# A change to a kernel

A Trainium2 kernel in Tile. Each change is traced through the code before it is run; then its result is given, and at the end why.

## The inputs

From the reference program:

~~~python
D_MODEL = 1024
BATCH = 1
SEQ = 1024
DEPTH = 1
DEC_BATCH = 8
DEC_SEQ = 1
PAST_LEN = 4096
PAGE_SIZE = 128
MIX_WIDTH = D_MODEL
MLA_HEADS = 8
MLA_HEAD_DIM = 64
ROPE_DIM = 32
KV_LORA = D_MODEL // 4
ATTN_WIDTH = MLA_HEADS * MLA_HEAD_DIM
CONV_CH = MIX_WIDTH - ATTN_WIDTH
CONV_K = 31
CONV_STATE = CONV_K - 1
MEM_TOKENS = 256
MEM_HEADS = 4
MEM_HEAD_DIM = D_MODEL // MEM_HEADS
D_FF = 4 * D_MODEL
Q_BLOCK = 128
ROPE_BASE = 10000.0
LN_EPS = 1e-5
ALPHA = (2.0 * DEPTH) ** 0.25
BETA = (8.0 * DEPTH) ** -0.25
Q_COLS = MLA_HEADS * (MLA_HEAD_DIM + ROPE_DIM)
IN_COLS = Q_COLS + KV_LORA + ROPE_DIM + 2 * CONV_CH
MLA_SCALE = (MLA_HEAD_DIM + ROPE_DIM) ** -0.5
MEM_SCALE = MEM_HEAD_DIM ** -0.5
kernel_name = 'hymba_mla_conformer_deepnorm_decoder_step'
_first_inputs = setup_inputs
_narrow_inputs = setup_inputs
~~~

The reference program's inputs, by name, type and shape:

~~~text
x_prompt: float32 [1, 1024, 1024]
x_sample: float32 [8, 1, 1024]
cache_ckv: float32 [1, 320, 128, 256]
cache_krope: float32 [1, 320, 128, 32]
state_conv: float32 [1, 8, 30, 512]
cache_mem_k: float32 [1, 8, 256, 4, 256]
cache_mem_v: float32 [1, 8, 256, 4, 256]
page_table: int32 [8, 32]
mem_prompt: float32 [1, 256, 1024]
w_in: float32 [1, 1024, 2080]
kv_norm_g: float32 [1, 256]
w_uk: float32 [1, 256, 8, 64]
w_uv: float32 [1, 256, 8, 64]
conv_w: float32 [1, 31, 512]
conv_b: float32 [1, 512]
conv_ln_g: float32 [1, 512]
conv_ln_b: float32 [1, 512]
w_o: float32 [1, 1024, 1024]
ln1_g: float32 [1, 1024]
ln1_b: float32 [1, 1024]
w_xq: float32 [1, 1024, 1024]
w_xk: float32 [1, 1024, 1024]
w_xv: float32 [1, 1024, 1024]
w_xo: float32 [1, 1024, 1024]
ln2_g: float32 [1, 1024]
ln2_b: float32 [1, 1024]
w_up: float32 [1, 1024, 4096]
w_down: float32 [1, 4096, 1024]
ln3_g: float32 [1, 1024]
ln3_b: float32 [1, 1024]
~~~

## The kernel

This version passes the check below. Parts that the changes do not touch are left out, as marked.

~~~python
from contextlib import ExitStack
import numpy as np
import concourse.bass as bass
import concourse.tile as tile
from concourse import bass_isa, mybir
from concourse._compat import with_exitstack
F32 = mybir.dt.float32
F32R = mybir.dt.float32r
BF16 = mybir.dt.bfloat16
I32 = mybir.dt.int32
AF = mybir.ActivationFunctionType
ALU = mybir.AluOpType
AX = mybir.AxisListType
PSUM = bass.MemoryType.PSUM
DRAM = bass.MemoryType.DRAM
P = 128
D = 1024
KD = D // P
S = 1024
NTL = S // P
DB = 8
NT = S + DB
CH = NT // 3
H = 8
HD = 64
RD = 32
QD = HD + RD
LAT = 256
CC = 512
NCT = CC // P
CK = 31
MT = 256
MH = 4
MHD = 256
FF = 4096
NF = FF // P
PAST = 4096
PAGE = 128
NPG = PAST // PAGE
NTOK = PAST // P
Q_COLS = H * QD
C0 = Q_COLS
G0 = Q_COLS + LAT + RD
EPS = 1e-5
ALPHA = 2.0 ** 0.25
MLA_SCALE = float(QD) ** -0.5
MEM_SCALE = float(MHD) ** -0.5
POOL_SHARE = (512, 512, 256, 256)
CLNB = 1
VRB = 3
VHB = 3
VLB = 3
SVE = ("pv", "pv", "pv", "pv")
VPER = {2: 2, 3: 2}
MIDN = 2
KWB = 3
KNB = 1
XHE = "aa"
XLE = "vp"
XBUF = 3
CLB = 3
NPRE = 3
PTB = 3
PRB = 3
MLAG = 2
MKB = 6
PX = 0
PW = 0
WHE = "papapapa"
WLE = "vvvvvvvv"
ORD4 = (0, 1, 2, 3, 4, 5, 6, 7, 8)
ORD7 = (0, 1, 2, 3, 8, 4, 5, 6, 7)
L3 = ((0, 512, "v"), (512, 768, "pp"), (768, 1024, "vv"))
LAST = (0, 256, 512, 768, 896, 1032)
KPRI = 0
SPRI = -50
VPRI = 0
WPRI = 0
CPRI = 0
CLNS = 6
CLNO = 2
def host_constants():
    half = RD // 2
    inv = np.exp(np.float32(-np.log(10000.0)) * np.arange(half, dtype=np.float32) / np.float32(half)).astype(np.float32)
    pos = np.concatenate([np.arange(S), [PAST]]).astype(np.float32)
    ang = pos[:, None] * inv[None, :]
    cos, sin = np.cos(ang).astype(np.float32), np.sin(ang).astype(np.float32)
    cos2 = np.concatenate([cos, cos], axis=1)
    sin2 = np.concatenate([-sin, sin], axis=1)
    rope = np.zeros((P, NTL + 1, 2, RD), np.float32)
    for i in range(NTL):
        rope[:, i, 0] = cos2[i * P:(i + 1) * P]
        rope[:, i, 1] = sin2[i * P:(i + 1) * P]
    rope[:, NTL, 0] = cos2[S]
    rope[:, NTL, 1] = sin2[S]
    ident = np.eye(P, dtype=np.float32)
    r = np.arange(P)
    mask = np.where(r[None, :] <= r[:, None], 0.0, -1e30).astype(np.float32)
    summ = np.zeros((P, 64), np.float32)
    for a in range(P):
        summ[a, (a // 16) * 8 + a % 8] = 1.0
    sel = np.zeros((DB, DB, P), np.float32)
    for b in range(DB):
        sel[b, b] = 1.0
    pexp = np.zeros((NPG, P), np.float32)
    for p in range(P):
        pexp[p // 4, p] = 1.0
    poff = np.zeros((P, 5), np.float32)
    for c in range(4):
        poff[:, c] = (r % 4) * 4 + c
    poff[:, 4] = r % 4
    return {
        "k_rope": rope.reshape(P, -1), "k_ident": ident, "k_mask": mask, "k_summ": summ,
        "k_sel": sel.reshape(DB, -1), "k_pexp": pexp, "k_poff": poff,
    }
@with_exitstack
def decoder_step(ctx: ExitStack, tc: tile.TileContext, I: dict, O: dict):
    nc = tc.nc
    V, A, G, T = nc.vector, nc.scalar, nc.gpsimd, nc.tensor
    def pool(name, bufs=1, side="left", space=None):
        kw = {"space": space} if space is not None else {"side": side}
        kw["reuse_waits"] = "tile"
        return tc.tile_pool(name=name, bufs=bufs, **kw)
    bank_pool = ctx.enter_context(pool("banks", space=PSUM))
    bank_order = list(range(8))
    class Banks:
        def __init__(self, **counts):
            free = list(bank_order)
            self.of = {tag: [free.pop(0) for _ in range(n)] for tag, n in counts.items()}
        def tile(self, shape, dtype, tag, name):
            b = self.of[tag].pop(0)
            self.of[tag].append(b)
            bank_order.remove(b)
            bank_order.append(b)
            return bank_pool.tile(shape, dtype, tag=f"bank{b}", bufs=1, name=name)
    def ff(ap):
        return ap.bitcast(F32)
    def cast(eng, dst, src):
        if eng == "a":
            return A.copy(dst, src)
        if eng == "v":
            return V.tensor_copy(dst, src)
        return G.tensor_scalar(dst, src, 1.0, 1.0, op0=ALU.mult, op1=ALU.mult)
    def lows(eng, dst, src, hi):
        return (V if eng == "v" else G).tensor_tensor(dst, src, ff(hi), op=ALU.subtract)
    def split(hi, lo, src, he="a", le="v"):
        return {he: cast(he, hi, src), le: lows(le, lo, src, hi)}
    def mm3(out, lh, ll, rh, rl, start, stop):
        T.matmul(out, lh, rh, start=start, stop=False)
        T.matmul(out, lh, rl, start=False, stop=False)
        T.matmul(out, ll, rh, start=False, stop=stop)
    kp = ctx.enter_context(pool("const"))
    ident = kp.tile([P, P], F32, name="ident")
    nc.sync.dma_start(ident, I["k_ident"])
    identb = kp.tile([P, P], BF16, name="identb")
    V.tensor_copy(identb, ident)
    mhalf = kp.tile([P, 1], F32, name="mhalf")
    G.memset(mhalf, -0.5)
    cvec = kp.tile([P, 3, NCT], F32, name="cvec")
    convw = kp.tile([P, NCT, CK], F32, name="convw")
    idx = kp.tile([P, DB, 5], I32, name="idx")
    qs = kp.tile([DB, Q_COLS], F32, name="qs")
    cs = kp.tile([DB, LAT + RD], F32, name="cs")
    mp = ctx.enter_context(pool("mix"))
    mix = mp.tile([P, KD, NT], F32, tag="m", name="mix")
    mixA, mixC = mix[:, :NCT], mix[:, NCT:]
    def rstd_of(pool_, var, rows, scale, name):
        r = pool_.tile([P, 1], F32, name=name)
        G.tensor_scalar(r[:rows], var, scale, EPS, op0=ALU.mult, op1=ALU.add)
        G.tensor_tensor(r[:rows], r[:rows], mhalf[:rows], op=ALU.pow)
        return r
    def ln_stats(pool_, parts, rows, name):
        st = pool_.tile([P, len(parts), 6], F32, name=name + "s")
        for n, a in enumerate(parts):
            V.bn_stats(st[:rows, n, :], a)
        mv = pool_.tile([P, 2], F32, name=name + "m")
        V.bn_aggr(mv[:rows], st[:rows].rearrange("p a b -> p (a b)"))
        r = rstd_of(pool_, mv[:rows, 1:2], rows, 1.0, name + "r")
        return mv, r
    with ExitStack() as c1:
        ps = Banks(tr=2, mm=6)
        xtp = c1.enter_context(pool("xta", side="right"))
        XH = xtp.tile([P, KD, NT], F32R, name="XH")
        XL = xtp.tile([P, KD, NT], F32R, name="XL")
        rope = xtp.tile([P, NTL + 1, 2, RD], F32, name="rope")
        kvg = xtp.tile([P, LAT], F32, name="kvg")
        def to_T(src, rows, dh, dl, c0, he="a", le="v"):
            if rows == P:
                for g in range(2):
                    t = ps.tile([P, 4, P], F32, tag="mm" if g else "tr", name="tr")
                    for k in range(4):
                        T.transpose(t[:, k, :], src[:, (4 * g + k) * P:(4 * g + k + 1) * P], ident)
                    split(dh[:, 4 * g:4 * g + 4, c0:c0 + P], dl[:, 4 * g:4 * g + 4, c0:c0 + P], t, he, le)
            else:
                t = ps.tile([P, KD, rows], F32, tag="tr", name="trs")
                for k in range(KD):
                    T.transpose(t[:, k, :], src[:rows, k * P:(k + 1) * P], ident[:rows, :rows])
                split(dh[:, :, c0:c0 + rows], dl[:, :, c0:c0 + rows], t, he, le)
        sp = c1.enter_context(pool("sp", side="right"))
        us = sp.tile([P, NCT, DB], F32, name="us")
        utail = sp.tile([CONV_S, CC], F32, name="utail")
        usn = sp.tile([DB, CC], F32, name="usn")
        wp = c1.enter_context(pool("w1", side="right"))
        WCOL = LAT + RD
        def load_w(cols):
            hs_, ls_ = [], []
            for g in range(2):
                raw = wp.tile([P, 4, WCOL], F32, tag="raw", bufs=2, name="wraw")
# ... lines 209 to 214 left out
                wh = wp.tile([P, 4, WCOL], F32R, tag="wh", bufs=3, name="wh")
                wl = wp.tile([P, 4, WCOL], F32R, tag="wl", bufs=3, name="wl")
# ... lines 217 to 223 left out
        def load_x(tiles):
            for i in tiles:
                rows = P if i < NTL else DB
                xin = p0.tile([P, D], F32, tag="xin", bufs=4, name="xin")
                src = I["x_prompt"][0, i * P:(i + 1) * P, :] if i < NTL else I["x_sample"].rearrange("b t d -> (b t) d")
                nc.sync.dma_start(xin[:rows], src)
                to_T(xin, rows, XH, XL, i * P)
        def small_loads():
# ... lines 232 to 235 left out
            poff = p0.tile([P, 5], F32, name="poff")
            nc.sync.dma_start(poff, I["k_poff"])
            pexp = p0.tile([NPG, P], F32, name="pexp")
            nc.sync.dma_start(pexp, I["k_pexp"])
            pti = p0.tile([NPG, DB], I32, name="pti")
            nc.sync.dma_start(pti, I["page_table"].rearrange("b g -> g b"))
            ptf = p0.tile([NPG, DB], F32, name="ptf")
            V.tensor_copy(ptf, pti)
            t = ps.tile([P, DB], F32, tag="tr", name="tpt")
            T.matmul(t, pexp, ptf, start=True, stop=True)
            for c in range(5):
                V.tensor_scalar(idx[:, :, c], t, 16.0 if c < 4 else 4.0, poff[:, c:c + 1], op0=ALU.mult, op1=ALU.add)
            cwn = p0.tile([CK, CC], F32, name="cwn")
            nc.sync.dma_start(cwn, I["conv_w"].rearrange("o k c -> (o k) c"))
            t = ps.tile([P, NCT, CK], F32, tag="tr", name="trw")
# ... lines 251 to 254 left out
            for g in range(2):
                sn = p0.tile([4 * CONV_S, CC], F32, tag="sn", bufs=2, name="sn")
                nc.sync.dma_start(sn, stn[g * 4 * CONV_S:(g + 1) * 4 * CONV_S, :])
                t = ps.tile([P, NCT, 4, CONV_S], F32, tag="tr", name="trc")
# ... lines 259 to 261 left out
                for k in range(NCT):
                    ext = p0.tile([P, 4, CONV_S], F32, tag="ext", bufs=2, name="ext")
                    V.tensor_tensor(ext, t[:, k], convw[:, k, None, 0:CONV_S].broadcast_to([P, 4, CONV_S]), op=ALU.mult)
                    V.reduce_sum(mixC[:, k, S + 4 * g:S + 4 * g + 4], ext, axis=AX.X)
        def glu_w(ct):
            return load_w([(G0 + ct * P, P), (G0 + CC + ct * P, P)])
# ... lines 268 to 272 left out
        for ct in range(NCT):
            wh, wl = w_next if ct == 0 else glu_w(ct)
            u = up.tile([P, CK - 1 + NT], F32, tag="u", bufs=4, name="u")
            us_.append(u)
            V.memset(u[:, 0:CK - 1], 0.0)
            for c in range(3):
                cols = slice(c * CH, (c + 1) * CH)
                pa = ps.tile([P, CH], F32, tag="mm", name="pa")
                pb = ps.tile([P, CH], F32, tag="mm", name="pb")
# ... lines 282 to 285 left out
                sg = wp.tile([P, CH], F32, tag="tmp", bufs=2, name="sg")
# ... lines 287 to 289 left out
            tt = ps.tile([P, 2, P], F32, tag="tr", name="trt")
# ... lines 291 to 300 left out
        qcp = tc.tile_pool(name="qc", bufs=1, side="left", reuse_waits="tile")
        qp = qcp.__enter__()
        qn = qp.tile([P, NTL, Q_COLS], F32, name="qn")
        cn = qp.tile([P, NTL, LAT + RD], F32, name="cn")
        def rotate(eng, x, n, tmp, rows, i):
            h = RD // 2
            cb = rope[:rows, i, 0, None, :].broadcast_to([rows, n, RD])
            s0 = rope[:rows, i, 1, None, 0:h].broadcast_to([rows, n, h])
            s1 = rope[:rows, i, 1, None, h:RD].broadcast_to([rows, n, h])
            eng.tensor_tensor(tmp[:, :, 0:h], x[:, :, h:RD], s0, op=ALU.mult)
            eng.tensor_tensor(tmp[:, :, h:RD], x[:, :, 0:h], s1, op=ALU.mult)
            eng.tensor_tensor(x, x, cb, op=ALU.mult)
            eng.tensor_tensor(x, x, tmp, op=ALU.add)
        wh, wl = load_w([(C0, LAT + RD)])
        for i in range(NTL + 1):
            rows, c0 = (P, i * P) if i < NTL else (DB, S)
            dst = cn[:, i, :] if i < NTL else cs
            t = ps.tile([P, LAT + RD], F32, tag="mm", name="pc")
# ... lines 319 to 321 left out
            sq = wp.tile([P, LAT], F32, tag="tmp", bufs=2, name="sq")
            ss = wp.tile([P, 1], F32, tag="ss", bufs=2, name="ss")
# ... lines 324 to 327 left out
            tmp = wp.tile([P, 1, RD], F32, tag="rt", bufs=2, name="rt")
# ... lines 329 to 335 left out
        for un in range(3):
            wh, wl = load_w([(un * 256, 256)])
            for i in range(NTL + 1):
                rows, c0 = (P, i * P) if i < NTL else (DB, S)
                dst = qn[:, i, :] if i < NTL else qs
                t = ps.tile([P, 256], F32, tag="mm", name="pq")
# ... lines 342 to 345 left out
                if un == 2:
                    tmp = wp.tile([P, H, RD], F32, tag="tmp", bufs=2, name="rtq")
                    rotate(G, dst[:rows].rearrange("p (h c) -> p h c", c=QD)[:, :, HD:], H, tmp[:rows], rows, i)
        for ct, u in enumerate(us_):
            cut = POOL_SHARE[ct]
            if cut:
                acc = mixC[:, ct, 0:cut]
                G.tensor_scalar(acc, u[:, 0:cut], convw[:, ct, 0:1], cvec[:, 0, ct:ct + 1], op0=ALU.mult, op1=ALU.add)
                for j in range(1, CK):
                    w = wp.tile([P, S], F32, tag="tap", bufs=2, name="tap")
                    A.activation(w[:, :cut], u[:, j:j + cut], AF.Copy, scale=convw[:, ct, j:j + 1])
                    G.tensor_tensor(acc, acc, w[:, :cut], op=ALU.add)
            if cut < S:
                acc = mixC[:, ct, cut:S]
                V.tensor_scalar(acc, u[:, cut:S], convw[:, ct, 0:1], cvec[:, 0, ct:ct + 1], op0=ALU.mult, op1=ALU.add)
                for j in range(1, CK):
                    V.scalar_tensor_tensor(acc, u[:, j + cut:j + S], convw[:, ct, j:j + 1], acc, op0=ALU.mult, op1=ALU.add)
            v = mixC[:, ct, S:NT]
            V.scalar_tensor_tensor(v, us[:, ct, :], convw[:, ct, CONV_S:CK], v, op0=ALU.mult, op1=ALU.add)
            V.tensor_scalar(v, v, cvec[:, 0, ct:ct + 1], None, op0=ALU.add)
    with ExitStack() as c3:
        ps = Banks(tr=2, pv=2, sc=4)
        ap_ = c3.enter_context(pool("at", side="right"))
        mf = ap_.tile([P, P], F32, tag="pr", bufs=PRB, name="mf")
        nc.sync.dma_start(mf, I["k_mask"])
        def lat_weights(nm):
            raw = ap_.tile([P, 2, H * HD], F32, tag="pr", bufs=PRB, name=nm + "raw")
            nc.sync.dma_start(raw, I[nm].rearrange("o (k p) h d -> p (o k) (h d)", p=P))
            wh = ap_.tile([P, 2, H * HD], F32R, name=nm + "h")
            wl = ap_.tile([P, 2, H * HD], F32R, name=nm + "l")
            split(wh, wl, raw, "p", "v")
            return wh, wl
        ukh, ukl = lat_weights("w_uk")
        uvh, uvl = lat_weights("w_uv")
        maskb = ap_.tile([P, P], BF16, name="maskb")
        V.tensor_copy(maskb, mf)
        LH = ap_.tile([P, 2, S], F32R, name="LH")
        LL = ap_.tile([P, 2, S], F32R, name="LL")
        KH = [ap_.tile([QD, S], F32R, name=f"KH{j}") for j in range(3)]
        KL = [ap_.tile([QD, S], F32R, name=f"KL{j}") for j in range(3)]
        for g in range(2):
            for k in range(2):
                t = ps.tile([P, 4, P], F32, tag="tr", name="trl")
                for i in range(4):
                    T.transpose(t[:, i, :], cn[:, 4 * g + i, k * P:(k + 1) * P], ident)
                split(LH[:, k, g * 512:(g + 1) * 512], LL[:, k, g * 512:(g + 1) * 512], t.rearrange("p a b -> p (a b)"))
            t = ps.tile([P, 4, P], F32, tag="tr", name="trk")
            for i in range(4):
                T.transpose(t[:RD, i, :], cn[:, 4 * g + i, LAT:], ident)
            tv = t[:RD].rearrange("p a b -> p (a b)")
            cols = slice(g * 512, (g + 1) * 512)
            split(KH[0][HD:, cols], KL[0][HD:, cols], tv)
            for j in (1, 2):
                cast("p", KH[j][HD:, cols], ff(KH[0][HD:, cols]))
                cast("p", KL[j][HD:, cols], ff(KL[0][HD:, cols]))
        vhl, QHL = {}, {}
        def values(h4):
            v = ap_.tile([P, NTL, 4, 2, HD], F32R, tag="vhl", bufs=1, name="vhl")
            hc = slice(h4 * 4 * HD, (h4 + 1) * 4 * HD)
            for i in range(NTL):
                t = ps.tile([P, 4, HD], F32, tag="pv", name="tv")
                tf = t.rearrange("p a b -> p (a b)")
                for k in range(2):
                    ic = slice(i * P, (i + 1) * P)
                    mm3(tf, LH[:, k, ic], LL[:, k, ic], uvh[:, k, hc], uvl[:, k, hc], k == 0, k == 1)
                split(v[:, i, :, 0, :], v[:, i, :, 1, :], t)
            vhl[h4] = v
        def keys(h):
            for g in range(2):
                t = ps.tile([P, 512], F32, tag="pv", name="tk")
                cols = slice(g * 512, (g + 1) * 512)
                hc = slice(h * HD, (h + 2) * HD)
                for k in range(2):
                    mm3(t, ukh[:, k, hc], ukl[:, k, hc], LH[:, k, cols], LL[:, k, cols], k == 0, k == 1)
                for j in range(2):
                    n = (h + j) % 3
                    split(KH[n][:HD, cols], KL[n][:HD, cols], t[j * HD:(j + 1) * HD])
        def queries(h):
            QH = ap_.tile([QD, S], F32R, tag="QH", bufs=2, name="QH")
            QL = ap_.tile([QD, S], F32R, tag="QL", bufs=2, name="QL")
            for g in range(2):
                t = ps.tile([P, 4, P], F32, tag="tr", name="trq")
                for i in range(4):
                    T.transpose(t[:QD, i, :], qn[:, 4 * g + i, h * QD:(h + 1) * QD], ident)
                tv = t[:QD].rearrange("p a b -> p (a b)")
                cols = slice(g * 512, (g + 1) * 512)
                A.mul(QH[:, cols], tv, MLA_SCALE)
                V.scalar_tensor_tensor(QL[:, cols], tv, MLA_SCALE, ff(QH[:, cols]), op0=ALU.mult, op1=ALU.subtract)
            QHL[h] = QH, QL
        prs, pts, os_, mla_end = {}, {}, {}, []
        def scores(h, i):
            g = i // 4
            QH, QL = QHL[h]
            kh, kl = KH[h % 3], KL[h % 3]
            w = (i + 1) * P
            ic = slice(i * P, (i + 1) * P)
            nbk = g + 1
            nm = ap_.tile([P, 2], F32, tag="nm", bufs=4, name="nm")
            scs = []
            for b in range(nbk):
                sc = ps.tile([P, 512], F32, tag="sc", name="sc")
                n = min(512, w - 512 * b)
                kc = slice(512 * b, 512 * b + n)
                last = b == i // 4
                mm3(sc[:, :n], QH[:, ic], QL[:, ic], kh[:, kc], kl[:, kc], True, not last)
                if last:
                    T.matmul(sc[:, n - P:n], identb, maskb, start=False, stop=True)
                V.reduce_max(nm[:, b:b + 1], sc[:, :n], axis=AX.X, negate=True)
                scs.append((sc, n))
            if nbk == 2:
                V.tensor_tensor(nm[:, 0:1], nm[:, 0:1], nm[:, 1:2], op=ALU.min)
            pr = ap_.tile([P, S], F32, tag="pr", bufs=PRB, name="pr")
            sm = ap_.tile([P, 2], F32, tag="sm", bufs=4, name="sm")
            for b, (sc, n) in enumerate(scs):
                A.activation(pr[:, 512 * b:512 * b + n], sc[:, :n], AF.Exp, bias=nm[:, 0:1], scale=1.0,
                             accum_out=sm[:, b:b + 1])
            if nbk == 2:
                V.tensor_tensor(sm[:, 0:1], sm[:, 0:1], sm[:, 1:2], op=ALU.add)
            V.reciprocal(sm[:, 0:1], sm[:, 0:1])
            G.tensor_scalar(pr[:, :w], pr[:, :w], sm[:, 0:1], 1.0, op0=ALU.mult, op1=ALU.mult)
            prs[h, i] = pr
        def weights(h, i):
            g, ii = i // 4, i % 2
            if ii == 0:
                pts[h, i // 2] = [(ap_.tile([P, 4, 256], F32R, tag="pth", bufs=PTB, name="pth"),
                                   ap_.tile([P, 4, 256], F32R, tag="ptl", bufs=PTB, name="ptl")) for _ in range(g + 1)]
            pr = prs.pop((h, i))
            for b in range(g + 1):
                nb = min(4, i + 1 - 4 * b)
                t = ps.tile([P, 4, P], F32, tag="tr", name="trp")
                for j in range(nb):
                    T.transpose(t[:, j, :], pr[:, (4 * b + j) * P:(4 * b + j + 1) * P], ident)
                pth, ptl = pts[h, i // 2][b]
                split(pth[:, :nb, ii * P:(ii + 1) * P], ptl[:, :nb, ii * P:(ii + 1) * P], t[:, :nb])
            if ii == 1:
                pt = pts.pop((h, i // 2))
                if i % 4 == 1:
                    os_[h, g] = ps.tile([P, 512], F32, tag="pv", name="o")
                o = os_[h, g]
                c0 = i % 4 // 2 * 256
                for j in range(i + 1):
                    q0 = P if j == i else 0
                    for n in range(2):
                        T.matmul(o[:, c0 + q0:c0 + 256], vhl[h // 4][:, j, h % 4].rearrange("p a b -> p (a b)"),
                                 pt[j // 4][n][:, j % 4, q0:], start=(c0 == j == n == 0),
                                 stop=(i % 4 == 3 and j == i and n == 1))
            if i % 4 == 3:
                o = os_.pop((h, g))
                dst = mixA[(h % 2) * HD:(h % 2 + 1) * HD, h // 2, g * 512:(g + 1) * 512]
                mla_end.append(A.copy(dst, o[HD:]))
                V.tensor_tensor(dst, o[:HD], dst, op=ALU.add)
        def conv_norm(i):
            rows, c0 = (P, i * P) if i < NTL else (DB, S)
            t = ps.tile([P, CC], F32, tag="sc", name="tl")
            for k in range(NCT):
                T.transpose(t[:rows, k * P:(k + 1) * P], mixC[:, k, c0:c0 + rows], ident)
            n = ap_.tile([P, CC], F32, tag="cln", bufs=CLNB, name="cln")
            A.copy(n[:rows], t[:rows])
            mv, r = ln_stats(ap_, [n[:rows]], rows, "cl")
            V.tensor_scalar(n[:rows], n[:rows], mv[:rows, 0:1], r[:rows], op0=ALU.subtract, op1=ALU.mult)
            t2 = ps.tile([P, NCT, P], F32, tag="tr", name="tl2")
            for k in range(NCT):
                T.transpose(t2[:, k, :rows], n[:rows, k * P:(k + 1) * P], ident[:rows, :rows])
            A.copy(mixC[:, :, c0:c0 + rows], t2[:, :, :rows])
        keys(0)
        queries(0)
        values(0)
        seq = [(h, i) for h in range(H) for i in range(NTL)]
        LAG = MLAG
        for n in range(len(seq) + LAG):
            if n < len(seq):
                h, i = seq[n]
                if i == 5 and h + 1 < H:
                    with tc.high_priority(offset=KPRI):
                        if h % 2 == 1:
                            keys(h + 1)
                        queries(h + 1)
                with tc.high_priority(offset=SPRI):
                    scores(h, i)
            if n >= LAG:
                h, i = seq[n - LAG]
                if i == 0 and h == 4:
                    with tc.high_priority(offset=VPRI):
                        values(1)
                with tc.high_priority(offset=WPRI):
                    weights(h, i)
            if n % CLNS == CLNO and n // CLNS < NTL + 1:
                with tc.high_priority(offset=CPRI):
                    conv_norm(n // CLNS)
        with tc.issue_after(mla_end[-1].ins):
            for c0 in (0, 512):
                sc = slice(c0, 512 if c0 == 0 else NT)
                for k in range(NCT):
                    A.activation(mixC[:, k, sc], mixC[:, k, sc], AF.Silu, bias=cvec[:, 2, k:k + 1],
                                 scale=cvec[:, 1, k:k + 1])
    qcp.__exit__(None, None, None)
    with ExitStack() as c2:
        ps = Banks(tr=3, st=1, main=1, rsc=1, pv=1, mk=1)
        rawp = tc.tile_pool(name="rawa", bufs=1, side="left", reuse_waits="tile")
        ra = rawp.__enter__()
        pmp = tc.tile_pool(name="pm", bufs=1, side="left", reuse_waits="tile")
        pm = pmp.__enter__()
        dp = c2.enter_context(pool("dec", side="right"))
        de = c2.enter_context(pool("dece", side="right"))
        ckv = I["cache_ckv"].rearrange("o n (s t) l -> (o n s) (t l)", t=8)
        krc = I["cache_krope"].rearrange("o n (s t) r -> (o n s) (t r)", t=32)
        raws, kraws = {}, {}
        def gather_rope(b):
            kraws[b] = de.tile([P, NTOK * RD], F32, tag="kr", bufs=2, name="kr")
            G.indirect_dma_start(kraws[b], None, krc, bass.IndirectOffsetOnAxis(ap=idx[:, b, 4:5], axis=0))
        def gather_part(b, c):
            raw = (dp if b % 2 else ra).tile([P, 8, LAT], F32, tag="raw", bufs=4, name="craw")
            G.indirect_dma_start(raw.rearrange("p t l -> p (t l)"), None, ckv,
                                 bass.IndirectOffsetOnAxis(ap=idx[:, b, c:c + 1], axis=0))
            raws.setdefault(b, []).append(raw)
        for b in range(2):
            for c in range(4):
                gather_part(b, c)
        uk = de.tile([P, 2, H * HD], F32, tag="kr", bufs=2, name="ukn")
        nc.sync.dma_start(uk, I["w_uk"].rearrange("o (k p) h d -> p (o k) (h d)", p=P))
        qT = dp.tile([QD, H, DB], F32, name="qT")
        t = ps.tile([P, H, DB], F32, tag="tr", name="tqs")
        for h in range(H):
            T.transpose(t[:QD, h, :], qs[:, h * QD:(h + 1) * QD], ident[:DB, :DB])
        V.tensor_scalar(qT, t[:QD], MLA_SCALE, None, op0=ALU.mult)
        main, rsc, probs, pvt = {}, {}, {}, {}
        def score_banks(b):
            main[b] = ps.tile([P, 512], F32, tag="main", name="main")
            rsc[b] = ps.tile([P, 4, P], F32, tag="rsc", name="rsc")
        score_banks(0)
        cT = dp.tile([P, 2, DB], F32, name="cT")
        krT = dp.tile([RD, DB], F32, name="krT")
        t = ps.tile([P, 3, DB], F32, tag="tr", name="tcs")
        for k in range(2):
            T.transpose(t[:, k, :], cs[:, k * P:(k + 1) * P], ident[:DB, :DB])
# ... lines 581 to 583 left out
        ukT = dp.tile([HD, H, LAT], F32, tag="cc", bufs=4, name="ukT")
        for k in range(2):
            for g in range(2):
                t = ps.tile([P, 4, P], F32, tag="tr", name="tuk")
# ... lines 588 to 590 left out
        ql = dp.tile([P, 2, DB, H], F32, name="ql")
        for k in range(2):
            t = ps.tile([P, H, DB], F32, tag="st", name="tql")
# ... lines 594 to 596 left out
        qr = dp.tile([RD, DB, H], F32, name="qr")
        V.tensor_copy(qr.rearrange("p b h -> p h b"), qT[HD:])
        summ = dp.tile([P, 64], F32, name="summ")
        nc.sync.dma_start(summ, I["k_summ"])
        ones = dp.tile([P, P], F32, name="ones")
        V.memset(ones, 1.0)
        pn = ra.tile([P, 3, DB, H], F32, name="pn")
# ... lines 604 to 606 left out
        t = ps.tile([P, DB, H], F32, tag="st", name="tsn")
# ... lines 608 to 611 left out
        SN = dp.tile([P, DB, H], F32, name="SN")
        V.tensor_copy(SN, t)
        ZW, ZR = 112, 64
        qst = [de.tile([P, 2, 2 * ZW + 16], F32R, name=f"qst{j}") for j in range(2)]
        qrs = [de.tile([P, 2 * ZR + 64], F32R, name=f"qrs{j}") for j in range(2)]
# ... lines 617 to 619 left out
        olT = dp.tile([P, 2, H, DB], F32, name="olT")
        def score_group(b, g):
# ... lines 622 to 632 left out
            for k in range(2):
                t = ps.tile([P, 4, P], F32, tag="tr", name="trc")
                for j in range(4):
                    T.transpose(t[:, j, :], raws[b][g // 2][:, (g % 2) * 4 + j, k * P:(k + 1) * P], ident)
                ch = de.tile([P, 512], F32R, tag="ch", bufs=3, name="ch")
                cl = de.tile([P, 512], F32R, tag="cl", bufs=CLB, name="cl")
# ... lines 639 to 642 left out
            if g % 4 == 3:
                t = ps.tile([P, 4, P], F32, tag="tr", name="trr")
                for q in range(4):
                    T.transpose(t[:, q, :], kraws[b][:, (g - 3 + q) * P:(g - 2 + q) * P], ident)
                rh = de.tile([P, 4, P], F32R, tag="rh", bufs=1, name="rh")
                rl = de.tile([P, 4, P], F32R, tag="rl", bufs=1, name="rl")
# ... lines 649 to 655 left out
        def softmax(b):
            mr = de.tile([P, 8, P], F32, tag="mr", name="mr")
            A.copy(mr[:, 0:4], main.pop(b).rearrange("p (j c) -> p j c", c=P))
            A.copy(mr[:, 4:8], rsc.pop(b))
            sb = ps.tile([P, 512], F32, tag="st", name="st")
# ... lines 661 to 666 left out
            mx = dp.tile([P, H], F32, tag="mx", bufs=2, name="mx")
# ... lines 668 to 671 left out
            m8 = dp.tile([H, 1], F32, tag="m8", bufs=2, name="m8")
            V.reduce_max(m8, mt, axis=AX.X)
            md = dp.tile([H, H], F32, tag="md", bufs=2, name="md")
# ... lines 675 to 677 left out
            ma = dp.tile([P, H], F32, tag="ma", bufs=2, name="ma")
            V.tensor_copy(ma, mab)
            E_ = dp.tile([P, NTOK + 1, H], F32, tag="E_", bufs=2, name="E_")
# ... lines 681 to 683 left out
            pp = dp.tile([P, NTOK, 2, H], F32R, tag="pp", bufs=2, name="pp")
            tail["pa"] = A.copy(pp[:, :, 0, :], E_[:, :NTOK])
            tail["pv"] = V.tensor_tensor(pp[:, :, 1, :], E_[:, :NTOK], ff(pp[:, :, 0, :]), op=ALU.subtract)
            sm = dp.tile([P, H], F32, tag="sm", bufs=2, name="sm")
            V.reduce_sum(sm, E_[:, :NTOK].rearrange("p t h -> p h t"), axis=AX.X)
            sab = sb[:, 392:392 + H]
            T.matmul(sab, ones, sm, start=True, stop=True)
            sa = dp.tile([P, H], F32, tag="sa", bufs=2, name="sa")
            V.tensor_tensor(sa, sab, E_[:, NTOK], op=ALU.add)
            V.reciprocal(sa, sa)
            probs[b] = E_, pp, sa
        def value_group(b, g):
            E_, pp, sa = probs[b]
            c, e = g // 2, g % 2
            if g == 0:
                pvt[b] = ps.tile([P, 512], F32, tag="pv", name="pv")
            cc = dp.tile([P, 4, 2, LAT], F32R, tag="cc", bufs=4, name="cc")
# ... lines 701 to 708 left out
            if g == 7:
                ob = dp.tile([16, 512], F32, tag="pp", bufs=2, name="ob")
# ... lines 711 to 716 left out
                on = dp.tile([P, 2, H], F32, tag="on", bufs=2, name="on")
                for k in range(2):
                    V.scalar_tensor_tensor(on[:, k], E_[:, NTOK], cT[:, k, b:b + 1], ot[:, k], op0=ALU.mult, op1=ALU.add)
                V.tensor_tensor(olT[:, :, :, b], on, sa[:, None, :].broadcast_to([P, 2, H]), op=ALU.mult)
                del probs[b], raws[b], kraws[b]
        def memory_kv():
            MH_ = pm.tile([P, KD, MT], F32R, name="MH_")
            ML_ = pm.tile([P, KD, MT], F32R, name="ML_")
            for m in range(2):
                for g in range(2):
                    xin = pm.tile([P, 512], F32, tag="kwl", bufs=KWB, name="min")
                    nc.sync.dma_start(xin, I["mem_prompt"][0, m * P:(m + 1) * P, g * 512:(g + 1) * 512])
                    t = ps.tile([P, 4, P], F32, tag="mk", name="trm")
# ... lines 730 to 732 left out
            for h in range(MH):
                for wname, oname in (("w_xk", "new_mem_k"), ("w_xv", "new_mem_v")):
                    acc = ps.tile([P, 2, MHD], F32, tag="mk", name="mk")
                    for q in range(4):
                        raw = pm.tile([P, 2, MHD], F32, tag="kwl", bufs=KWB, name="kraw")
                        wh = pm.tile([P, 2, MHD], F32R, tag="kwh", bufs=2, name="kwh")
                        nc.sync.dma_start(raw, I[wname][0, q * 256:(q + 1) * 256, h * MHD:(h + 1) * MHD]
                                          .rearrange("(k p) c -> p k c", p=P))
                        wl = pm.tile([P, 2, MHD], F32R, tag="kwl", bufs=KWB, name="kwl")
# ... lines 742 to 747 left out
                    o = pm.tile([P, 2, MHD], F32, tag="kwh", bufs=2, name="ko")
                    cast("a", o, acc)
                    nc.sync.dma_start(O[oname][0, 0, :, h, :].rearrange("(m p) d -> p m d", p=P), o)
        LAG = 2
# ... lines 752 to 765 left out
        uv = dp.tile([P, 2, H * HD], F32, name="uvn")
        nc.sync.dma_start(uv, I["w_uv"].rearrange("o (k p) h d -> p (o k) (h d)", p=P))
        t = ps.tile([HD, H, DB], F32, tag="st", name="tov")
# ... lines 769 to 775 left out
    spill = ctx.enter_context(tc.tile_pool(name="spill", bufs=1, space=DRAM))
    X1 = spill.tile([NT, D], F32, name="X1")
    xtb = ctx.enter_context(pool("xtb"))
    XH = xtb.tile([P, KD, NT], F32R, name="XHb")
    XL = xtb.tile([P, KD, NT], F32R, name="XLb")
    def tile_cols(i):
        return (P, i * P) if i < NTL else (DB, S)
    def load_square(wp, nm, hp=None, **slot):
        out, last = [], {}
        whs = hp.tile([P, KD, D], F32R, name=f"{nm}h", **slot) if hp else None
        for k in range(KD):
            raw = wp.tile([P, D], F32, tag=f"l{k + 1}", name=f"{nm}r{k}")
            nc.sync.dma_start(raw, I[nm][0, k * P:(k + 1) * P, :])
            wh = whs[:, k] if hp else wp.tile([P, D], F32R, name=f"{nm}h{k}")
            wl = wp.tile([P, D], F32R, tag=f"l{k}", name=f"{nm}l{k}")
            last.update(split(wh, wl, raw, WHE[k], WLE[k]))
            out.append((wh, wl))
        return out, last.values()
    def load_gb(pl, n):
        gb = pl.tile([P, 2, D], F32, name=f"gb{n}")
        for j, s in enumerate("gb"):
            nc.sync.dma_start(gb[:, j, :], I[f"ln{n}_{s}"].rearrange("o c -> (o c)").partition_broadcast(P))
        return gb
    def normalise(dst, src, mv, r, gb, rows, cols=slice(0, D)):
        V.scalar_tensor_tensor(dst, src, mv[:rows, 0:1], gb[:rows, 0, cols], op0=ALU.subtract, op1=ALU.mult)
        V.scalar_tensor_tensor(dst, dst, r[:rows], gb[:rows, 1, cols], op0=ALU.mult, op1=ALU.add)
    def columns_of(ps, src, rows, c0):
        if rows == P:
            for g in range(2):
                t = ps.tile([P, 4, P], F32, tag="tr", name="tr")
                for k in range(4):
                    T.transpose(t[:, k, :], src[:, (4 * g + k) * P:(4 * g + k + 1) * P], ident)
                split(XH[:, 4 * g:4 * g + 4, c0:c0 + P], XL[:, 4 * g:4 * g + 4, c0:c0 + P], t)
        else:
            t = ps.tile([P, KD, rows], F32, tag="tr", name="trs")
            for k in range(KD):
                T.transpose(t[:, k, :], src[:rows, k * P:(k + 1) * P], ident[:rows, :rows])
            split(XH[:, :, c0:c0 + rows], XL[:, :, c0:c0 + rows], t)
    def project_norm(ps, pl, wts, residual, gb, keep, order, mid):
        def product(tiles):
            xs, acc = [], []
            for i in tiles:
                x = pl.tile([P, D], F32, tag="x", bufs=XBUF, name="x")
                nc.sync.dma_start(x[:tile_cols(i)[0]], residual(i))
                xs.append(x)
                acc.append([ps.tile([P, 512], F32, tag="mm", name="po") for _ in range(2)])
# ... lines 822 to 828 left out
            for i, x, ts in zip(tiles, xs, acc):
                rows, _ = tile_cols(i)
                for n, t in enumerate(ts):
                    cols = slice(n * 512, (n + 1) * 512)
                    V.scalar_tensor_tensor(x[:rows, cols], x[:rows, cols], ALPHA, t[:rows], op0=ALU.mult, op1=ALU.add)
            return xs
        ready = product(order[:NPRE])
# ... lines 836 to 845 left out
    def x_in(i):
        return I["x_prompt"][0, i * P:(i + 1) * P, :] if i < NTL else I["x_sample"].rearrange("b t d -> (b t) d")
    with ExitStack() as c4:
        ps = Banks(mm=6, tr=2)
        wp = c4.enter_context(pool("wo", side="left"))
        xqp = tc.tile_pool(name="wxq", bufs=1, side="right", reuse_waits="tile")
        xq = xqp.__enter__()
        pl = c4.enter_context(pool("p4", side="right"))
        def split_mix(i):
            rows, c0 = tile_cols(i)
            cols = slice(c0, c0 + rows)
            for j, m in enumerate((mixA, mixC)):
                split(XH[:, 4 * j:4 * j + 4, cols], XL[:, 4 * j:4 * j + 4, cols], m[:, :, cols], XHE[j], XLE[j])
# ... lines 859 to 869 left out
        def load_xq(h):
            xp = xqs[h % 2]
            wh, wl = xp.tile([P, KD, 256], F32R, tag="wh", name="xwh"), []
            for g in range(2):
                ks = slice(NCT * g, NCT * g + NCT)
                raw = (xqs[1] if h else wp).tile([P, NCT, 256], F32, tag="raw" if h else "l8", name="xwr")
                nc.sync.dma_start(raw, I["w_xq"][0, g * 512:(g + 1) * 512, h * 256:(h + 1) * 256]
                                  .rearrange("(k p) c -> p k c", p=P))
                wl.append(xp.tile([P, NCT, 256], F32R, tag=f"l{g}", name="xwl"))
                split(wh[:, ks], wl[g], raw, "p", "v")
            return wh, wl
# ... lines 881 to 883 left out
    qxp = tc.tile_pool(name="qx", bufs=1, side="left", reuse_waits="tile")
    qx = qxp.__enter__()
    sxp = tc.tile_pool(name="sx", bufs=1, side="left", reuse_waits="tile")
    sx = sxp.__enter__()
    so = sx.tile([P, DB, 2, MH], F32, name="so")
    onesx = sx.tile([P, P], F32, name="onesx")
    V.memset(onesx, 1.0)
    Q2 = []
    q2s = qx.tile([P, KD, DB], F32, name="q2s")
    sel = qx.tile([DB, DB], F32R, name="sel")
    V.tensor_copy(sel, ident[:DB, :DB])
    hxp = tc.tile_pool(name="hx", bufs=1, side="left", reuse_waits="tile")
    hx = hxp.__enter__()
    def load_kv(h):
        kn_ = hx.tile([P, 2, MHD], F32, tag="kn", bufs=KNB, name="kn")
        nc.sync.dma_start(kn_, O["new_mem_k"][0, 0, :, h, :].rearrange("(m p) d -> p m d", p=P))
        vh = hx.tile([P, 2, MHD], F32R, tag="vh", bufs=2, name="vh")
        vl = hx.tile([P, 2, MHD], F32R, tag="vl", bufs=2, name="vl")
        vr = hx.tile([P, 2, MHD], F32, tag="kn", bufs=KNB, name="vr")
        nc.sync.dma_start(vr, O["new_mem_v"][0, 0, :, h, :].rearrange("(m p) d -> p m d", p=P))
        kh = hx.tile([P, 2, MT], F32R, tag="kh", bufs=2, name="kh")
        kl = hx.tile([P, 2, MT], F32R, tag="kl", bufs=2, name="kl")
        t = ps.tile([P, 2, 2, P], F32, tag="tr", name="tkx")
# ... lines 907 to 912 left out
    with ExitStack() as c5:
# ... lines 914 to 916 left out
        q2ab = mp.tile([P, 4, 2, NT], F32R, tag="m", name="q2ab")
        def sample_scores(h):
            t = ps.tile([DB, 2, P], F32, tag="sq", name="tq2")
            for k in range(2):
                T.transpose(t[:, k, :], q2s[:, 2 * h + k, :], ident)
            qn_ = ks.tile([DB, 2, MHD], F32R, tag="qn", bufs=2, name="q2n")
            split(qn_[:, 0, :], qn_[:, 1, :], t.rearrange("p a b -> p (a b)"))
            for g in range(4):
                kt = ks.tile([P, 2, 2, MHD], F32, tag="kt", bufs=3, name="kt")
                for j in range(2):
                    nc.sync.dma_start(kt[:, j], I["cache_mem_k"][0, 2 * g + j, :, h, :].rearrange("(m p) d -> p m d", p=P))
                qb = ps.tile([P, 2, MHD], F32, tag="qb", name="qb")
# ... lines 929 to 932 left out
                for j in range(2):
                    for m in range(2):
                        jk = ks.tile([P, MHD], F32, tag="jk", bufs=1, name="jk")
                        V.scalar_tensor_tensor(jk, kt[:, j, m, :], 1.0, qb[:, j, :], op0=ALU.mult, op1=ALU.mult,
                                               accum_out=so[:, 2 * g + j, m, h:h + 1])
        for h in range(MH):
            qh, qlo = (q2ab[:, 2 * h + j] if h < 2 else qx.tile([P, 2, NT], F32R, name=f"q2{j}{h}") for j in range(2))
# ... lines 940 to 943 left out
            for e in range(2):
                for c in (2, 0, 1):
                    cols = slice(c * CH, (c + 1) * CH)
                    t = ps.tile([P, CH], F32, tag="mm", name="px")
# ... lines 948 to 959 left out
    with ExitStack() as c6:
        ps = Banks(tr=2, sc=2, ov=2, oa=2)
        pl = c6.enter_context(pool("p6", side="right"))
        pz = pl.tile([P, DB, 2, 2, MH, DB], F32R, name="pz")
        G.memset(ff(pz), 0.0)
        def sample_softmax():
            NB = DB * MH
            mx = sx.tile([P, DB, MH], F32, name="mxs")
            V.tensor_tensor(mx, so[:, :, 0, :], so[:, :, 1, :], op=ALU.max)
            t = ps.tile([P, 512], F32, tag="oa", name="tsm")
            T.transpose(t[:NB, 0:P], mx.rearrange("p b h -> p (b h)"), ident)
            m1 = sx.tile([NB, 1], F32, name="m1s")
            V.reduce_max(m1, t[:NB, 0:P], axis=AX.X)
            md = sx.tile([NB, NB], F32, name="mds")
# ... lines 974 to 979 left out
            sm = sx.tile([P, DB, MH], F32, name="sms")
            V.tensor_tensor(sm, so[:, :, 0, :], so[:, :, 1, :], op=ALU.add)
            T.matmul(t[:, 256:256 + NB], onesx, sm.rearrange("p b h -> p (b h)"), start=True, stop=True)
            sa = sx.tile([P, DB, MH], F32, name="sas")
            V.reciprocal(sa, t[:, 256:256 + NB].rearrange("p (b h) -> p b h", h=MH))
            for m in range(2):
                V.tensor_tensor(so[:, :, m, :], so[:, :, m, :], sa, op=ALU.mult)
# ... lines 987 to 989 left out
        def sample_values(b):
            if b == 0:
                acc.extend(ps.tile([64, 512], F32, tag="oa", name="oa") for _ in range(2))
            for m in range(2):
                w = pz[:, b, m].rearrange("p a h b -> p (a h b)")
                for n in range(2):
                    vr = pl.tile([P, 512], F32, tag="vsr", bufs=VRB, name="vsr")
                    nc.sync.dma_start(vr, I["cache_mem_v"][0, b, m * P:(m + 1) * P, 2 * n:2 * n + 2].rearrange("p h d -> p (h d)"))
                    vh = pl.tile([P, 512], F32R, tag="vsh", bufs=VHB, name="vsh")
                    vl = pl.tile([P, 512], F32R, tag="vsl", bufs=VLB, name="vsl")
# ... lines 1000 to 1002 left out
        def sample_out():
            ob = pl.tile([64, D], F32, tag="ob", name="obs")
            for n in range(2):
                A.copy(ob[:, n * 512:(n + 1) * 512], acc[n])
            t = ps.tile([P, KD, 64], F32, tag="ov", name="tos")
            for k in range(KD):
                T.transpose(t[:, k, :], ob[:, k * P:(k + 1) * P], ident[:64, :64])
            os_ = pl.tile([P, KD, DB], F32, name="os")
            ol_ = pl.tile([P, KD, DB], F32, name="ol")
            for h in range(MH):
                ks = slice(2 * h, 2 * h + 2)
                A.copy(ol_[:, ks, :], t[:, ks, 32 + h * DB:32 + (h + 1) * DB])
                V.tensor_tensor(os_[:, ks, :], t[:, ks, h * DB:(h + 1) * DB], ol_[:, ks, :], op=ALU.add)
            split(XH[:, :, S:NT], XL[:, :, S:NT], os_, "v", "v")
        for h in range(MH):
            kh, kl, vh, vl = kv
            qh, qlo = Q2[h]
            for g in range(2):
                pth = pl.tile([P, 2, 512], F32R, tag="pxh", bufs=2, name="pxh")
                ptl = pl.tile([P, 2, 512], F32R, tag="pxl", bufs=2, name="pxl")
                for ii in range(2):
                    sc = ps.tile([P, 2, MT], F32, tag="sc", name="scx")
# ... lines 1025 to 1029 left out
                    nm = pl.tile([P, 2], F32, tag="nm", bufs=4, name="nmx")
                    V.reduce_max(nm, sc, axis=AX.X, negate=True)
                    pr = pl.tile([P, 2, MT], F32, tag="prx", bufs=3, name="prx")
                    sm = pl.tile([P, 2], F32, tag="smx", bufs=4, name="smx")
                    for j in range(2):
                        A.activation(pr[:, j, :], sc[:, j, :], AF.Exp, bias=nm[:, j:j + 1], scale=1.0, accum_out=sm[:, j:j + 1])
                    V.reciprocal(sm, sm)
                    for j in range(2):
                        G.tensor_scalar(pr[:, j, :], pr[:, j, :], sm[:, j:j + 1], 1.0, op0=ALU.mult, op1=ALU.mult)
                    t = ps.tile([P, 2, 2, P], F32, tag="tr", name="tpx")
                    for m in range(2):
                        for j in range(2):
                            T.transpose(t[:, m, j, :], pr[:, j, m * P:(m + 1) * P], ident)
                    tv = t.rearrange("p m j c -> p m (j c)")
                    cols = slice(ii * 256, (ii + 1) * 256)
                    split(pth[:, :, cols], ptl[:, :, cols], tv)
                for e in range(2):
                    o = ps.tile([P, 512], F32, tag="ov", name="ov")
# ... lines 1048 to 1065 left out
    with ExitStack() as c7:
        ps = Banks(mm=6, tr=2)
        wp = c7.enter_context(pool("wxo", side="left"))
        ufp = tc.tile_pool(name="wu", bufs=1, side="right", reuse_waits="tile")
# ... lines 1070 to 1073 left out
        def x1_of(i):
            rows, c0 = tile_cols(i)
            return X1[c0:c0 + rows, :]
        ups = {}
        def load_up(f):
            raw = uf.tile([P, KD, P], F32, tag="fraw", bufs=3, name="uraw")
            nc.sync.dma_start(raw, I["w_up"][0, :, f * P:(f + 1) * P].rearrange("(k p) c -> p k c", p=P))
            wh = uf.tile([P, KD, P], F32R, tag="uh", bufs=3, name="uh")
            wl = uf.tile([P, KD, P], F32R, tag="ul", bufs=3, name="ul")
            split(wh, wl, raw, "p", "v")
            ups[f] = wh, wl
        project_norm(ps, pl, wts, x1_of, gb, None, ORD7, lambda: (load_up(0), load_up(1)))
    with ExitStack() as c8:
        ps = Banks(up=4, dn=4)
        wp = c8.enter_context(pool("wf", side="left"))
        YT = mp.tile([P, KD, NT], F32, tag="m", name="YT")
        for c in range(3):
            cols = slice(c * CH, (c + 1) * CH)
            V.tensor_tensor(YT[:, :, cols], ff(XH[:, :, cols]), ff(XL[:, :, cols]), op=ALU.add)
        hs, ds_ = {}, {}
        GRP = 2
        NG = NF // GRP
        def up(f):
# ... lines 1097 to 1099 left out
            raw = uf.tile([P, D], F32, tag="fraw", bufs=3, name="draw")
            nc.sync.dma_start(raw, I["w_down"][0, f * P:(f + 1) * P, :])
            dh = wp.tile([P, D], F32R, tag="dh", bufs=3, name="dh")
            dl = wp.tile([P, D], F32R, tag="dl", bufs=3, name="dl")
            split(dh, dl, raw, "p", "v")
            ds_[f] = dh, dl
            hh = wp.tile([P, NT], F32R, tag="hh", bufs=4, name="hh")
            hl = wp.tile([P, NT], F32R, tag="hl", bufs=4, name="hl")
            hs[f] = hh, hl
            for c in range(3):
                cols = slice(c * CH, (c + 1) * CH)
                t = ps.tile([P, CH], F32, tag="up", name="pu")
                for k in range(KD):
                    mm3(t, wh[:, k, :], wl[:, k, :], XH[:, k, cols], XL[:, k, cols], k == 0, k == KD - 1)
                r = wp.tile([P, CH], F32, tag="r", bufs=2, name="r")
# ... lines 1115 to 1118 left out
        def down(g, a, b, k):
            fs = range(g * GRP, (g + 1) * GRP)
            kc, cols = slice(k * P, (k + 1) * P), slice(a, b)
            t = ps.tile([P, b - a], F32, tag="dn", name="pd")
            for f in fs:
                mm3(t, ds_[f][0][:, kc], ds_[f][1][:, kc], hs[f][0][:, cols], hs[f][1][:, cols], f == fs[0], f == fs[-1])
            y = YT[:, k, cols]
            if g == 0:
                V.scalar_tensor_tensor(y, y, ALPHA, t, op0=ALU.mult, op1=ALU.add)
            else:
                V.tensor_tensor(y, y, t, op=ALU.add)
        for g in range(NG):
            for f in range(g * GRP, (g + 1) * GRP):
# ... lines 1132 to 1137 left out
        gain = uf.tile([P, D], F32, tag="uh", bufs=3, name="gain3")
        bias = uf.tile([P, D], F32, tag="ul", bufs=3, name="bias3")
        for t, nm in ((gain, "ln3_g"), (bias, "ln3_b")):
            nc.sync.dma_start(t, I[nm].rearrange("o c -> (o c)").partition_broadcast(P))
        def last_norm(i):
            rows, c0 = tile_cols(i)
            tt = []
            for g in range(2):
                t = pt.tile([P, 512], F32, tag="ty", name="ty")
# ... lines 1147 to 1150 left out
            mr = wp.tile([P, 1], F32, name="mr", tag="mr", bufs=3)
            V.scalar_tensor_tensor(mr[:rows], mv[:rows, 0:1], -1.0, r[:rows], op0=ALU.mult, op1=ALU.mult)
            y = uf.tile([P, D], F32, tag="fraw", bufs=3, name="y")
            for a, b, how in L3:
                cols = slice(a, b)
                src = tt[a // 512][:rows, a % 512:a % 512 + b - a]
                if how == "v":
                    V.scalar_tensor_tensor(y[:rows, cols], src, mv[:rows, 0:1], gain[:rows, cols], op0=ALU.subtract, op1=ALU.mult)
                    V.scalar_tensor_tensor(y[:rows, cols], y[:rows, cols], r[:rows], bias[:rows, cols], op0=ALU.mult, op1=ALU.add)
                    continue
                A.activation(y[:rows, cols], src, AF.Identity, bias=mr[:rows], scale=r[:rows])
                for e, v, op in zip(how, (gain, bias), (ALU.mult, ALU.add)):
                    (G if e == "p" else V).tensor_tensor(y[:rows, cols], y[:rows, cols], v[:rows, cols], op=op)
            dst = O["y_p"][0, c0:c0 + rows, :] if i < NTL else O["y_s"].rearrange("b t d -> (b t) d")
# ... lines 1165 to 1173 left out
CONV_S = CK - 1
_INS = ["x_prompt", "x_sample", "cache_ckv", "cache_krope", "state_conv", "cache_mem_k", "cache_mem_v", "page_table",
        "mem_prompt", "w_in", "kv_norm_g", "w_uk", "w_uv", "conv_w", "conv_b", "conv_ln_g", "conv_ln_b", "w_o",
        "ln1_g", "ln1_b", "w_xq", "w_xk", "w_xv", "w_xo", "ln2_g", "ln2_b", "w_up", "w_down", "ln3_g", "ln3_b"]
_OUTS = [("y_p", (1, S, D)), ("y_s", (DB, 1, D)), ("new_ckv_p", (1, 1, S, LAT)), ("new_krope_p", (1, 1, S, RD)),
         ("new_conv_p", (1, 1, CK - 1, CC)), ("new_mem_k", (1, 1, MT, MH, MHD)), ("new_mem_v", (1, 1, MT, MH, MHD)),
         ("new_ckv_s", (1, DB, 1, LAT)), ("new_krope_s", (1, DB, 1, RD)), ("new_conv_s", (1, DB, CK - 1, CC))]
def kernel(**inputs):
# ... lines 1182 to 1187 left out
    for n, a in feed.items():
        arrays["in_" + n] = a
        ins[n] = nc.dram_tensor("in_" + n, a.shape, mybir.dt.from_np(a.dtype), kind="ExternalInput").ap()
    for n, shape in _OUTS:
        outs[n] = nc.dram_tensor("out_" + n, shape, F32, kind="ExternalOutput").ap()
# ... lines 1193 to 1197 left out
~~~

## The check

Each version is built for the chip and then run in the instruction-level simulator with its race detector on. The run must end, and the outputs must be finite and agree with the reference within bounds. A version can fail by a data race, a semaphore race, a deadlock, NaN or inf, wrong values, a read of memory that it has not written, or a refusal by the build. The simulator fills memory that was never written with NaN and refuses most reads of bytes that still belong to an earlier tile. Tile gives a tile its slot at its first write; tiles of one tag take their slots in the order in which the code first writes them, while other ready work may be reordered; a deadlock over slots is found when the kernel is built.

## Change 1, to the kernel above

~~~diff
--- before.py
+++ after.py
@@ -460,9 +460,8 @@
                 A.activation(pr[:, 512 * b:512 * b + n], sc[:, :n], AF.Exp, bias=nm[:, 0:1], scale=1.0,
                              accum_out=sm[:, b:b + 1])
             if nbk == 2:
-                V.tensor_tensor(sm[:, 0:1], sm[:, 0:1], sm[:, 1:2], op=ALU.add)
-            V.reciprocal(sm[:, 0:1], sm[:, 0:1])
-            G.tensor_scalar(pr[:, :w], pr[:, :w], sm[:, 0:1], 1.0, op0=ALU.mult, op1=ALU.mult)
+                G.tensor_tensor(sm[:, 0:1], sm[:, 0:1], sm[:, 1:2], op=ALU.add)
+            G.tensor_scalar(pr[:, :w], pr[:, :w], sm[:, 0:1], 1.0, op0=ALU.divide, op1=ALU.mult)
             prs[h, i] = pr
         def weights(h, i):
             g, ii = i // 4, i % 2
~~~

### Trace

1. The diff has one hunk, in `scores`. Line one moves the `nbk == 2` sum `sm[:, 0:1] + sm[:, 1:2]` from `V` to `G`. Line two removes `V.reciprocal(sm[:, 0:1], sm[:, 0:1])`. Line three changes `op0` of the `G.tensor_scalar` on `pr[:, :w]` from `ALU.mult` to `ALU.divide`. The buffers touched are `sm` (`[P, 2]` F32, tag "sm", 4 slots) and `pr` (`[P, S]` F32, tag "pr", `PRB` = 3 slots). No bank, shape or tag changes.

2. Are the operands of the moved sum legal for `G`? `sm` comes from `ap_`, which is `pool("at", side="right")` with no `space`, so it is SBUF. The PSUM page forbids GpSimd any PSUM operand, and none appears: `sc` is still read only by `V.reduce_max` and `A.activation`. Both inputs and the output are F32 on 128 partitions starting at partition 0. In-place `G.tensor_tensor` already occurs in `rstd_of`, `r` onto `r`, and elementwise in place reads each value before it is written. The placement is legal.

3. Who writes `sm` before `G` reads it? Trip i = 0: g = 0, `nbk` = 1, w = 128. The loop over `scs` runs once with n = 128; `accum_out=sm[:, 0:1]` is written. The `if` is skipped, so the unwritten column 1 is never read; the divide uses `sm[:, 0:1]` only. Trip i = 3: w = 512, still `nbk` = 1. Trip i = 4: g = 1, `nbk` = 2, w = 640; b = 0 has n = 512 and b = 1 has n = 128, so both columns come from the two `activation` calls. Trip i = 7: w = 1024, n = 512 twice. Every column read has been written.

4. Is `pr` complete over `:w`? At i = 4 the exponentials fill 0:512 and 512:640, exactly `:640`. At i = 0 they fill 0:128. The divide touches nothing beyond them, and `weights` transposes blocks 0 to i only.

5. What orders ScalarE's accumulator write against the Pool read, now that `V` is no longer between them? The sum names `sm` as operand, so the write-then-read dependency is on a traced tile, and the framework emits the cross-engine semaphore. For `nbk` = 1 the divide itself depends on the `activation`, through both `pr` and `sm[:, 0:1]`. No manual semaphore existed for the removed reciprocal, so no wait is orphaned.

6. Does the new Pool-to-Pool pair race? The Trainium skill's "GPSIMD Engine Reference" warns that a Pool instruction can read stale bytes when a different core wrote them in the previous instruction. Here the sum writes `sm[p, 0]`, and the divide reads `sm[p, 0]` as the scalar of partition p. Core k owns partitions 16k to 16k+15 in both, so reader and writer are the same core; moreover the read-after-write is a tracked tile dependency. That hazard does not reach this pair.

7. Can the slots deadlock? The last reader of `sm` was `G.tensor_scalar` before and still is. With four slots, the fifth `sm`, for i = 4, waits for the divide of i = 0, which needs only that trip's `activation` output. Likewise a `pr` slot is freed by transposes in `weights`, which lags by `MLAG` = 2: at n = 3 the fourth allocation needs the tile of n = 0, whose `weights` was emitted at n = 2. The sum on `G` waits only on ScalarE work of its own trip, and no `G` instruction produces anything those exponentials need from a later trip. No cycle forms.

8. Is the arithmetic right? Previously the result was `pr * (1/sm) * 1.0`. With `op0=ALU.divide` the tensor is the left operand and the scalar the right, as in the kernel's `op0=ALU.subtract` with the mean as scalar, giving `pr / sm * 1.0`. If the order were reversed the probabilities would be wrong, but no reversing flag is given. Is the divisor ever zero? `nm` is the negated row maximum, the `min` of two negated maxima for `nbk` = 2, so one exponential is about 1 and the sum is at least about 1. Masked scores near -1e30 give 0, and 0 divided by the sum is 0. F32 rounding moves by a last bit or so.

9. Does `G` accept `ALU.divide`? The printed code gives `G` `mult`, `add`, `subtract` and `pow`, the last being a harder operation on the same engine. The Trainium skill does not say which ALU operations Pool's `tensor_scalar` takes; the code supplies no refusal and no proof, so this stays a residual build risk. A low-precision check has no hold, since all operands are F32.

10. Other readers of `sm`: none in `weights`, which takes only `prs` from `scores`. Nothing expects a reciprocal there, so no second consumer is broken.

11. Weighing: data, order, slots and values all close. The riskiest new access is the Pool read of both `sm` columns, closed by the two `accum_out=sm[:, b:b + 1]` writes for `nbk` = 2. The open item is Pool's acceptance of the divide. The forecast is that the version passes.

Verdict before the run: it passes the check (chance of passing: 86 in 100).

### Result

The version was refused by the build.

~~~text
AssertionError: tensor_scalar on nc.gpsimd: op0=divide and op1=mult must each be one of bypass, add, subtract, mult, max, min, is_equal, is_gt, is_ge, is_le, is_lt, the Pool engine's TENSOR_SCALAR op set (neuron-cc: NCC_IXCG966 "Instruction engine check failed (Pool)"; a bit-vector op pair is a Vector-engine-only form there, NCC_IBIR766). not_equal and the bit-vector ops run on nc.vector.tensor_scalar; divide, pow, mod and abs_max on neither engine's tensor_scalar
  line 1193, in kernel: decoder_step(tc, ins, outs)
  line 523, in decoder_step: scores(h, i)
  line 464, in scores: G.tensor_scalar(pr[:, :w], pr[:, :w], sm[:, 0:1], 1.0, op0=ALU.divide, op1=ALU.mult)
~~~

## Trying a fix

The build refuses `G.tensor_scalar(pr[:, :w], pr[:, :w], sm[:, 0:1], 1.0, op0=ALU.divide, op1=ALU.mult)` at line 464: `divide` is in neither engine's `tensor_scalar` set, while `mult` is. The third line of the change brought it in. Step 9 left this open, but its comparison with `pow` fails: the printed `pow`, in `rstd_of`, is a `G.tensor_tensor`, and the message bars it from `tensor_scalar` too. No other printed line divides. To keep the change, a repair here supplies 1/sum on `G` without `V.reciprocal`. Raising the sum to -0.5 with `mhalf`, in the form `rstd_of` already uses, and multiplying by it twice gives that factor. The removed reciprocal stays removed and the moved sum stays on `G`; moving the divide to `V` would be refused as well.

~~~diff
--- before.py
+++ after.py
@@ -462,5 +462,6 @@
             if nbk == 2:
                 G.tensor_tensor(sm[:, 0:1], sm[:, 0:1], sm[:, 1:2], op=ALU.add)
-            G.tensor_scalar(pr[:, :w], pr[:, :w], sm[:, 0:1], 1.0, op0=ALU.divide, op1=ALU.mult)
+            G.tensor_tensor(sm[:, 0:1], sm[:, 0:1], mhalf, op=ALU.pow)
+            G.tensor_scalar(pr[:, :w], pr[:, :w], sm[:, 0:1], sm[:, 0:1], op0=ALU.mult, op1=ALU.mult)
             prs[h, i] = pr
         def weights(h, i):
~~~

Both forms are printed on `G`: `tensor_tensor` with `pow` in `rstd_of`, and `tensor_scalar` with two pointer scalars in the convolution. The sum is at least about 1, so the power is finite, and its square is the reciprocal up to a few last-bit roundings. No tile or byte is added; each partition's scalar stays with one core and the tile dependencies are tracked. The remaining risks are rounding against the bounds and a changed schedule, both small. Chance of passing: 93 in 100.

The patched version passed the check.

The run confirms that this version builds and that its outputs agree within bounds; it was not run on a chip. The patch cures the fault for the check: the refused operation is gone, the `nbk == 2` sum stays on `G` and no reciprocal returns to `V`. It gives up the single-instruction divide for one more Pool instruction. No run tested the moved sum alone.

## Why change 1 failed

The rule that decides the case is that an ALU operation is admitted per engine and per instruction form, and it comes from the build's message. Shapes, slots, values and ordering play no part. Before the change, `V.reciprocal(sm[:, 0:1], sm[:, 0:1])` supplied the factor, so the scaling on `G` needed only a product.

On a chip. The build refuses this version, so no program exists and nothing reaches a chip.

The trace in hindsight. Step 9 went wrong. It asked the right question and then left it as a "residual build risk", leaning on `pow` as "a harder operation on the same engine", though the printed use is another instruction form. Step 11 then ranked the Pool read of the `sm` columns as the riskiest new access and forecast a pass, although the open question of step 9 was the one that decided.

The printed code gave a hint: `rstd_of` does its `mult`/`add` in `G.tensor_scalar` but takes the power through `tensor_tensor`, and every printed `G.tensor_scalar` before the change uses only `mult` and `add`. `divide` appears nowhere in the printed kernel before the change. The hint raises doubt but does not prove the rule.

Step 8 worked out operand order and rounding for an instruction that could not be built; its bound on the sum still serves the patched version, where the power needs a positive base. The slot counts of step 7 hold: four `sm` slots, three `pr` slots, a lag of two. The patched version keeps them and passed, so no second fault showed.

To carry over. When an edit gives `tensor_scalar` a new ALU operation, check that operation against the set allowed for that instruction form on that engine. Its use in `tensor_tensor` on the same engine is no evidence, as `pow` shows here.
